# A change to a kernel

A Trainium2 kernel in raw Bass. Each change is traced through the code before it is run; then its result is given, and at the end why.

## The inputs

From the reference program:

~~~python
D_MODEL = 1024
BATCH = 1
SEQ = 256
DEPTH = 2
N_MIXERS = 2
SB_HEADS = 16
SB_HEAD_DIM = D_MODEL // SB_HEADS
SB_BLOCK = 128
RET_HEADS = 4
RET_QK_DIM = D_MODEL // RET_HEADS
RET_V_DIM = 2 * D_MODEL // RET_HEADS
RET_CHUNK = 128
ROPE_BASE = 10000.0
MLP_HIDDEN = 4 * D_MODEL
RMS_EPS = 1e-6
GN_EPS = 1e-6
N_SB_LAYERS = (DEPTH + N_MIXERS - 1) // N_MIXERS
N_RET_LAYERS = DEPTH // N_MIXERS
F32 = jnp.float32
DEPTH_2 = 1
N_META = 16
BLOCK = 128
PAD = BLOCK - N_META
EPS = 1e-6
NEG_INF = -1e30
H_A = 8
DK_A = 128
DV_A = 128
CONV_K = 4
CHUNK = 64
H_B = 8
DH_B = 128
FORGET_BIAS = 2.0
N_KEYS = 128
N_EXPERTS = N_KEYS * N_KEYS
H_P = 8
D_QP = 256
TOPK = 16
PEER_BLOCK = 256
A_QK = H_A * DK_A
A_V = H_A * DV_A
B_W = H_B * DH_B
BRANCH_W = A_V
CONV_CH = 2 * A_QK + A_V
IN_SIZES = (CONV_CH, A_V, H_A, H_A, 3 * B_W, H_B, 2 * D_MODEL)
IN_COLS = 2 * A_QK + 2 * A_V + 2 * H_A + 3 * B_W + H_B + 2 * D_MODEL
_drawn_inputs = setup_inputs
def setup_inputs(seed=0):
    out = dict(first_inputs(seed))
    for name, value in second_inputs(seed + 1).items():
        if name != "x":
            out[name + "_2"] = value
    return out
def setup_inputs(seed=0):
    import zlib
    import numpy as np
    out = dict(_drawn_inputs(seed))
    spreads = {}
    factors = {'norm_mix_2': 4.606,
     'o_norm_a_2': 8.0,
     'q_norm_b_2': 8.0,
     'k_norm_b_2': 8.0,
     'f_bias_2': 4.861,
     'norm_ffn_2': 8.0,
     'peer_wq_2': 4.04,
     'peer_sub_keys_2': 3.98,
     'expert_u_2': 4.446,
     'expert_v_2': 4.003}
    for name, (base, spread) in spreads.items():
        noise = np.random.default_rng([zlib.crc32(name.encode()), seed]).standard_normal(out[name].shape)
        drawn = base * np.exp(spread * noise) if base else spread * noise
        out[name] = jnp.asarray(drawn.astype(out[name].dtype))
    for name, factor in factors.items():
        out[name] = (out[name] * factor).astype(out[name].dtype)
    return out
~~~

## The kernel

This version passes the check below. Parts that the changes do not touch are left out, as marked.

~~~python
from contextlib import ExitStack
import numpy as np
import concourse.bass as bass
from concourse import mybir
F32 = mybir.dt.float32
F32R = mybir.dt.float32r
I32 = mybir.dt.int32
U32 = mybir.dt.uint32
ALU = mybir.AluOpType
ACT = mybir.ActivationFunctionType
AX = mybir.AxisListType.X
P = 128
D = 1024
KD = D // P
S = 256
NT = S // P
META = 16
SM = META + S
# ... lines 19 to 21 left out
H2, DH = 8, 128
HG = 4
CONV_K = 4
CONV_CH = 3 * H2 * DH
KEYS, TOPK, PEER_H = 128, 16, 8
EPS = 1e-6
BANK = 512
# ... lines 29 to 31 left out
NUV = 16
EARLY = 9
# ... lines 34 to 41 stand in the diff
ROWS_K = BLK // BANK
LN_EXP = "natural_log_exp_and_others"
TILES = [(0, META), (META, P), (META + P, P)]
# ... lines 45 to 60 left out
    at = np.cumsum([0, CONV_CH, D, H2, H2, CONV_CH, H2, 2 * D])
# ... lines 62 to 77 left out
    where, at = {}, 0
# ... lines 79 to 88 left out
    before = (p < f)
# ... lines 90 to 112 left out
def vectors(a):
    conv = a["conv_w_2"][0].reshape(CONV_K, CONV_CH // P, P).transpose(2, 1, 0).reshape(P, -1)
# ... lines 115 to 123 left out
    rows = {"g_final": a["g_final"], "g_peer": a["norm_ffn_2"][0]}
# ... lines 125 to 129 left out
        self.sem, self.start, self.total = nc.alloc_semaphore(name), {}, 0
# ... lines 131 to 133 left out
    def at(self, stage, k):
        return self.start[stage] + k
class Steps:
    def __init__(self, nc, name):
        self.sem, self.n = nc.alloc_semaphore(name), 0
# ... lines 139 to 145 left out
COLS = (("mlp_up0", 16), ("ret_qk", 8), ("mlp_up1", 16), ("conv", 12), ("branch_b", 4), ("queries", 8))
STREAM = (("sb_v", 4), ("sb_qk", 8), ("sb_out", 4), ("mlp_up0", 16), ("mlp_down0", 16), ("ret_qk", 8), ("ret_vg", 16),
# ... lines 148 to 153 stand in the diff
TURNED = (("sb", 8), ("mlp0", 8), ("ret", 8), ("ret_out", 8), ("mlp1", 8), ("mixer", 8), ("peer", 8))
HALF_BLOCKS = [(name, s, sub) for name, n in (("fa_qkv", 12), ("delta_z", 4), ("gates", 8), ("branch_a", 4))
# ... lines 156 to 160 left out
FILL_AT = {(g, p): len(CONV_FILLS) + sum(len(x) for x in DELTA_POINTS[:g]) + i for g in range(2) for i, p in enumerate(DELTA_POINTS[g])}
# ... lines 162 to 168 left out
ROW_BUFFER, ROW_TURN, ROW_PRIOR = [], [], []
# ... lines 170 to 183 left out
class Program:
    def __init__(self, nc, ins, out, where):
        self.nc, self.ins, self.out, self.where = nc, ins, out, where
        self.pe, self.dve, self.act, self.pool, self.sp = nc.tensor, nc.vector, nc.scalar, nc.gpsimd, nc.sync
        self.memory()
        self.signals()
    def place(self, name, shape, dt=F32):
        n = 4 * int(np.prod(shape[1:]))
        t = self.nc.alloc_sbuf_tensor_at(name, shape, dt, offset=self.top)
        self.top += (n + 31) // 32 * 32
        self.most = max(self.most, self.top)
        return t
    def place_constants(self, group):
        t = self.place("sb_" + group, [P, self.ins["constants_" + group].shape[1]])
        for name, (rows, at, n) in self.where[group].items():
            self.C[name] = t[0:rows, at:at + n]
        return t
    def memory(self):
        nc = self.nc
        self.top = self.most = (nc.sbuf_base + 63) // 32 * 32
        self.C = {}
        self.psum = nc.alloc_psum_tensor("banks", [P, 8 * BANK], F32)
# ... lines 206 to 236 left out
        self.top = stage
# ... lines 238 to 244 left out
        self.top = stage
# ... lines 246 to 249 left out
        self.top = stage
# ... lines 251 to 256 left out
        self.top = after_always
        self.lam = self.place("lam", [P, 10, SM])
# ... lines 259 to 264 left out
        self.top = max(self.top, mlp_end)
        self.hg = self.place("h_gained", [P, NT, D])
        self.meta_rows = self.place("meta_normed", [META, D])
        self.top = delta
# ... lines 269 to 272 left out
        for old, new in (("dkb", "dM"), ("dgam", "dB")):
# ... lines 274 to 279 left out
            kept = self.place(old, [P, HG, SM])
            self.top = max(self.top, end)
            self.d_kb, self.d_gam = (kept, None) if old == "dkb" else (self.d_kb, kept)
        at = self.top
        self.d_states = self.place("dS", [P, 2, HG * P])
        self.top = at
# ... lines 286 to 290 left out
        self.d_ktail = self.place("dkt", [P, 3, HG * P])
        self.d_bv = self.place("dbv", [P, 3, HG * P])
        after_delta = self.top
        self.top = delta
        self.y = [self.place("gates0", [P, KD, S]), None]
        self.fa_x = self.place("fa_x", [P, 2, NT, SM])
        self.fa_p = self.place("fa_p", [P, 5, P])
        self.fa_v = self.place("fa_v", [P, 3, H2 * P])
        self.fa_stat = self.place("fa_stat", [P, H2, 3, NT])
        at = self.top
        self.fa_sq = self.place("fa_sq", [P, 2, H2, SM])
        after_sq, self.top = self.top, at
        self.branch = [[self.place(f"branch_{n}0", [P, KD, S], F32R) for n in ("hi", "lo")]]
        self.top = max(self.top, after_sq, after_delta)
        at = self.top
# ... lines 306 to 311 stand in the diff
        self.tokens = self.place("tokens", [P, NT, D])
        self.scores = self.place("key_scores", [P, NT, 2 * PEER_H * KEYS])
        self.queries = self.place("queries", [P, 2, 2, S])
        self.pick_from = self.place("pick_from", [P, 2 * KEYS])
        rest = self.top
        self.pick_rest = self.place("pick_rest", [P, 2 * KEYS])
        self.top = rest
# ... lines 319 to 330 left out
        self.index = self.place("index", [P, UNITS, TOPK], I32)
# ... lines 332 to 336 left out
        self.top = slots
# ... lines 338 to 341 left out
        self.top = after_h
# ... lines 343 to 345 left out
    def signals(self):
# ... lines 347 to 362 left out
        self.st, at = {}, 0
# ... lines 364 to 397 left out
        self.h_normed, self.tokens_ready = nc.alloc_semaphore("h_normed"), nc.alloc_semaphore("tokens_ready")
# ... lines 399 to 408 left out
        (self.sb_log, self.sb_kept, self.sb_capped, self.sb_out_hi) = (
            nc.alloc_semaphore("sb_" + n) for n in ("log_made", "kept", "capped", "out_hi"))
# ... lines 411 to 420 left out
        (self.small_hi_made, self.small_lo_made, self.small_done, self.lam_exp_b, self.lam_exp_a, self.lam_y, self.lam_soft,
         self.lam_cum, self.lam_eg, self.lam_tail, self.lam_ready, self.tok_turned, self.tok_ready) = (
            nc.alloc_semaphore(n) for n in (
                "small_hi", "small_lo", "small_rows", "lam_exp_b", "lam_exp_a", "lam_y", "lam_soft", "lam_cum", "lam_eg",
                "lam_tail", "lam_ready", "tok_turned", "tok_ready"))
        self.conv_silu = nc.alloc_semaphore("conv_silu")
        self.conv_moved = nc.alloc_semaphore("conv_padded")
        self.rms_sq, self.rms_sums, self.rms_read, self.rms_ready, self.rms_scaled = (
            s(n) for n in ("rms_squares", "rms_sums", "rms_read", "rms_roots", "rms_scaled"))
        for name, squares, n in (("conv", 8, 8), ("outs", 2, 12)):
            self.rms_sq.plan(name, squares)
            for signal in (self.rms_sums, self.rms_read, self.rms_ready, self.rms_scaled):
# ... lines 433 to 439 stand in the diff
        for group in range(2):
            for n, k in names.items():
                self.d[n].plan(group, k)
        self.first_query = len(HALF_BLOCKS) // 2 + 1
# ... lines 444 to 450 stand in the diff
        self.merged_hi = nc.alloc_semaphore("merged_hi")
        self.v_in = [nc.alloc_semaphore(f"last_v_landed{j}") for j in range(APART)]
        self.first_half = len(HALF_BLOCKS) // 2 + 2
        self.keyed, self.scored = nc.alloc_semaphore("key_products"), nc.alloc_semaphore("key_scores_moved")
        self.uv_in = [nc.alloc_semaphore(f"uv_landed{j}") for j in range(NUV)]
        (self.indexed, self.neg_top, self.gate_exp, self.dots, self.gelu, self.coefs, self.diags, self.added, self.final) = (
            nc.alloc_semaphore(n) for n in ("indices", "neg_top", "gate_exp", "dots", "gelu", "coefs", "diagonals", "rows_added",
# ... lines 458 to 460 left out
    def bank(self, b, width=BANK):
        return self.psum[:, b * BANK:b * BANK + width]
    def banks(self, first, n, width=BANK):
        return self.psum[:, first * BANK:(first + n) * BANK].rearrange("p (b n) -> p b n", b=n)[:, :, 0:width]
    def sync_blocks(self):
        w, own = self.ins["weights"], N_BLOCKS - AHEAD
        for b in range(own):
            if b == own - 1:
                self.sp.wait_ge(self.rows_done.sem, self.rows_done.at("mix_out", 4))
                self.sync_ahead(own)
# ... lines 471 to 476 stand in the diff
    def sync_ahead(self, b):
        j = b - (N_BLOCKS - AHEAD)
        self.sp.dma_start(self.ahead[j][:, :], self.ins["weights"][b]).then_inc(self.ahead_full[j], 16)
# ... lines 480 to 484 left out
    def scalar_split(self, b):
# ... lines 486 to 492 left out
        for p in range(PARTS):
            f = slice(p * n, (p + 1) * n)
            self.act.activation(self.w_hi[b % SLOTS][:, f], raw[:, f], ACT.Copy).then_inc(self.hi_made, 1)
    def vector_split(self, b, parts=range(PARTS)):
# ... lines 497 to 499 left out
        for p in parts:
            f = slice(p * n, (p + 1) * n)
            self.dve.wait_ge(self.hi_made, PARTS * b + p + 1)
            self.dve.tensor_tensor(self.w_lo[b % SLOTS][:, f], self.landing(b)[0][:, f], self.w_hi[b % SLOTS][:, f],
                                   ALU.subtract).then_inc(self.lo_made, 1)
    def gpsimd_split(self, b, p):
# ... lines 506 to 509 left out
        self.pool.tensor_tensor(self.w_lo[b % SLOTS][:, f], self.landing(b)[0][:, f], self.w_hi[b % SLOTS][:, f],
                                ALU.subtract).then_inc(self.lo_made, 1)
# ... lines 512 to 1095 left out
    def scalar_retention(self):
# ... lines 1097 to 1100 left out
        for hd in range(RET_H):
            for gate, dst, func, put in ((0, self.ret_v, ACT.Copy, self.ret_v_put), (1, self.ret_g, ACT.Silu, self.ret_g_put)):
# ... lines 1103 to 1106 left out
                for t in range(NT):
                    act.activation(dst[:, t, self.head_columns(hd)], self.bank(4 + 2 * gate + t), func,
                                   scale=self.rstd[:, t:t + 1]).then_inc(put, 1)
# ... lines 1110 to 1285 left out
        for name, roots, sums, made in (("mixer", self.mixer_root, self.mixer_sum, self.mixer_sums), ("final", self.rstd, self.final_sum, self.final_sums)):
# ... lines 1287 to 1319 left out
        for _ in range(n):
            self.pe.matmul(self.bank(bank, 3 * P), self.C["ones"][:, :], self.t_now[:, 0:3 * P], start=True, stop=True)
    def scalar_mixer_norm(self):
        self.act.wait_ge(self.turned.sem, self.turned.at("mixer", 4))
        self.act.activation(self.junk_a[:, 0:S], self.bank(2, S), ACT.Copy).then_inc(self.roots_moved.sem, 1)
        for k in range(KD):
            self.act.wait_ge(self.pieces_scaled, k + 2)
            self.act.activation(self.x[0][:, k, META:SM], self.piece_scaled(k), ACT.Copy).then_inc(self.turned_hi.sem, 1)
    def vector_mixer_norm(self):
        dve = self.dve
        dve.wait_ge(self.turned_hi.sem, self.turned_hi.at("mixer", 1))
        dve.tensor_tensor(self.x[1][:, :, 0:META], self.meta_scaled(), self.x[0][:, :, 0:META], ALU.subtract).then_inc(self.turned_lo.sem, 1)
        dve.wait_ge(self.small_hi_made, 1)
        dve.tensor_tensor(self.small[1][:, :, :], self.C["small"].rearrange("p (k n) -> p k n", k=KD), self.small[0][:, :, :],
                          ALU.subtract).then_inc(self.small_lo_made, 1)
        dve.wait_ge(self.turned_lo.sem, self.turned_lo.at("mixer", 1))
        dve.wait_ge(self.roots_moved.sem, self.roots_moved.at("mixer", 1))
        for k in range(KD + 1):
# ... lines 1338 to 1342 left out
            if k:
                dve.wait_ge(self.turned_hi.sem, self.turned_hi.at("mixer", k + 1))
                dve.tensor_tensor(self.x[1][:, k - 1, META:SM], self.piece_scaled(k - 1), self.x[0][:, k - 1, META:SM],
                                  ALU.subtract).then_inc(self.turned_lo.sem, 1)
        self.vector_split(self.st["mlp_down1"].first + self.st["mlp_down1"].n - 1 + SLOTS)
        for t in range(NT):
            dve.wait_ge(self.rooted.sem, self.rooted.at("final", t + 1))
# ... lines 1350 to 1360 stand in the diff
    def small_rows(self, g):
        return self.bank(6, SM)[32 * g:32 * g + H2, :]
    def tensor_small(self):
        pe = self.pe
        pe.wait_ge(self.small_lo_made, 1)
        for k in range(KD):
            mm = self.product(self.bank(6, SM)[0:SMALL_W, :], [y[:, k, :] for y in self.small], [y[:, k, :] for y in self.x],
                              k == 0, k == KD - 1)
        mm.then_inc(self.small_done, 1)
    def scalar_lam(self, i):
        act, row = self.act, self.row
        if i == 0:
            act.preload_act_table_set(LN_EXP)
            act.wait_ge(self.small_done, 1)
            act.activation(row("u"), self.small_rows(0), ACT.Exp, scale=-1.0).then_inc(self.lam_exp_b, 1)
            act.activation(self.stat[0:H2, 0:1], self.C["a_log"][:, :], ACT.Exp).then_inc(self.lam_exp_a, 1)
        elif i == 2:
            act.wait_ge(self.lam_cum, 1)
            act.activation(row("eG"), row("G"), ACT.Exp).then_inc(self.lam_eg, 1)
            for c, n in TILES:
                act.activation(row("tail")[:, c:c + n], row("G")[:, c:c + n], ACT.Exp, scale=-1.0,
                               bias=row("G")[:, c + n - 1:c + n]).then_inc(self.lam_tail, 1)
# ... lines 1383 to 1406 left out
                scan = dve.tensor_tensor_scan(row("G")[:, c:c + n], ones[:, 0:n], row("g")[:, c:c + n], 0.0, ALU.mult, ALU.add)
# ... lines 1408 to 1416 left out
            step.of(dve.scalar_tensor_tensor(row("nbe"), row("beta"), -1.0, row("eG"), ALU.mult, ALU.mult))
# ... lines 1418 to 1422 left out
            dve.tensor_tensor_scan(row("ncum"), row("u"), row("t"), 0.0, ALU.mult, ALU.add).then_inc(self.lam_ready, 1)
# ... lines 1424 to 1437 left out
    def token_scalar(self, t, j, h):
        o = (4 * t + j) * H2 + h
        return self.tok[0:TILES[t][1], o:o + 1]
# ... lines 1441 to 1453 left out
        act.activation(squares, squares, ACT.Exp, scale=-0.5).then_inc(self.rms_ready.sem, 1)
# ... lines 1455 to 1461 left out
                pe.wait_ge(self.freed_a.sem, self.freed_a.at("conv", s - 2))
# ... lines 1463 to 1474 left out
            pe.wait_ge(self.rms_sq.sem, self.rms_sq.at("conv", c + 1))
            if c < 3:
                pe.wait_ge(self.freed_a.sem, self.freed_a.at("conv", st.n - 2 + c))
            else:
                pe.wait_ge(self.rms_read.sem, self.rms_read.at("conv", c - 2))
# ... lines 1480 to 1482 left out
        pe.wait_ge(self.rms_read.sem, self.rms_read.at("conv", 8))
# ... lines 1484 to 1493 left out
                act.wait_ge(self.cols_done_v.sem, self.cols_done_v.at("conv", s - 3))
# ... lines 1495 to 1514 left out
        act.wait_ge(self.cols_done_v.sem, self.cols_done_v.at("conv", s + 1))
# ... lines 1516 to 1524 left out
            dve.wait_ge(self.freed_a.sem, self.freed_a.at("conv", s + 1))
# ... lines 1526 to 1545 left out
            dve.wait_ge(self.rms_ready.sem, self.rms_ready.at("conv", c + 1))
# ... lines 1547 to 1550 left out
    def each(self, constant, n, at=0):
# ... lines 1552 to 1565 left out
        return sum(len(self.active(l)) for l in range(1, lvl)) + self.active(lvl).index(t) + 1
# ... lines 1567 to 1589 left out
    def scalar_fill(self, i):
        act = self.act
# ... lines 1592 to 1597 stand in the diff
            act.activation(self.spent(0)[:, c // HG, c % HG, :], self.bank(FILL_BANK, S), ACT.Silu).then_inc(self.fill_moved, 1)
        else:
            act.activation(self.y[c // KD][:, c % KD, :], self.bank(FILL_BANK, S), ACT.Copy if c // KD else ACT.Sigmoid).then_inc(self.fill_moved, 1)
# ... lines 1601 to 1607 left out
        if (group, point) in FILL_AT:
# ... lines 1609 to 1613 left out
    def tensor_delta(self, group):
        pe, C, d = self.pe, self.C, self.d
        q, k, v = self.group_qkv(group)
        def wait(name, n):
# ... lines 1618 to 1634 stand in the diff
            tile = slice(c, c + n)
            kk, qk, kt, vt = (self.bank(b)[0:n, :] for b in range(4))
            if t:
                wait("prod_used", t)
            for hh in range(HG):
                mm = pe.matmul(kk[:, hh * n:(hh + 1) * n], k[:, hh, tile], self.d_kb[:, hh, tile], start=True, stop=True)
                if t:
                    mm = pe.matmul(qk[:, hh * n:(hh + 1) * n], k[:, hh, tile], q[:, hh, tile], start=True, stop=True)
            mm.then_inc(d["prod"].sem, 1)
            if t:
                wait("turn_used", t)
# ... lines 1646 to 1648 left out
            mm.then_inc(d["turn"].sem, 1)
            fill(3 + t)
            wait("masked", t + 1)
# ... lines 1652 to 1657 left out
        wait("A", 3)
        for lvl in range(1, 7):
            for t in self.active(lvl):
# ... lines 1661 to 1663 left out
                if lvl > 1:
                    wait("T", self.level_count(lvl - 1, t))
                else:
                    wait("T0", t + 1)
# ... lines 1668 to 1694 left out
        H = [slice(hh * P, (hh + 1) * P) for hh in range(HG)]
        for t, (c, n) in enumerate(TILES):
# ... lines 1697 to 1699 left out
            if t:
                ks = self.bank(0)
# ... lines 1702 to 1704 left out
                mm.then_inc(d["ks"].sem, 1)
                fill(19 + 2 * t)
                wait("rhs", t)
# ... lines 1708 to 1713 left out
            wait("vn", t + 1)
            if t < 2:
# ... lines 1716 to 1718 left out
                mm.then_inc(d["sp"].sem, 1)
# ... lines 1720 to 1730 left out
    def scalar_delta(self, group):
# ... lines 1732 to 1735 left out
        for c, n in TILES:
            act.wait_ge(d["rows_used"].sem, d["rows_used"].at(group, 1))
            act.activation(self.d_gam[0:n, :, c:c + n], self.d_gam[0:n, :, c:c + n], ACT.Exp).then_inc(d["gam"].sem, 1)
        fill(1)
        fill(2)
        for t, (c, n) in enumerate(TILES):
# ... lines 1742 to 1749 stand in the diff
            act.activation(self.of("dA", t), self.bank(4 + t)[0:n, 0:HG * n].rearrange("p (h n) -> p h n", h=HG),
                           ACT.Copy).then_inc(d["A"].sem, 1)
        fill(6)
        fill(7)
        for lvl in range(1, 7):
            for t in self.active(lvl):
                n, i, whole = TILES[t][1], self.level_count(lvl, t), self.whole(lvl, t)
                rows, cols = (P // 2, P // 2) if whole else (n, n)
                act.wait_ge(d["M"].sem, d["M"].at(group, i))
                act.activation(self.of("dM", t)[0:rows, :, 0:n // 2],
                               self.level_bank(t, 0)[0:rows, 0:HG * n // 2].rearrange("p (h n) -> p h n", h=HG), ACT.Copy)
                act.activation(self.of("dT", t)[0:rows, :, 0:cols],
                               self.level_bank(t, 1)[0:rows, 0:HG * cols].rearrange("p (h n) -> p h n", h=HG),
                               ACT.Copy).then_inc(d["M1"].sem, 1)
            fill(6 + 2 * lvl)
            fill(7 + 2 * lvl)
        for t, (c, n) in enumerate(TILES):
# ... lines 1767 to 1771 left out
            act.activation(self.d_vn[0:n, :], self.bank(1)[0:n, :], ACT.Copy).then_inc(d["vn"].sem, 1)
            fill(20 + 2 * t)
        fill(25)
    def vector_delta(self, group):
        dve, d, step = self.dve, self.d, self.v_step
        q, k, v = self.group_qkv(group)
        last = self.d_last
        def wait(name, n):
# ... lines 1780 to 1791 stand in the diff
        if group == 0:
# ... lines 1793 to 1802 stand in the diff
        fill(2)
        dve.wait_ge(step.sem, step.n)
        for t, (c, n) in enumerate(TILES):
# ... lines 1806 to 1808 left out
            wait("prod", t + 1)
            wait("gam", t + 1)
            first = dve.tensor_tensor(at, kk[:, 0:HG * n].rearrange("p (h n) -> p h n", h=HG), self.d_gam[0:n, :, tile], ALU.mult)
            if t == 0:
                first.then_inc(d["prod_used"].sem, 1)
                wait("prod_used", 1)
# ... lines 1815 to 1817 left out
            dve.tensor_tensor(at, at, self.each("earlier", n), ALU.mult).then_inc(d["masked"].sem, 1)
            if t:
                x = self.d_attn[:, t - 1, :].rearrange("p (h n) -> p h n", h=HG)
                dve.tensor_tensor(x, qk[:, :].rearrange("p (h n) -> p h n", h=HG), self.d_gam[0:n, :, tile],
                                  ALU.mult).then_inc(d["prod_used"].sem, 1)
                wait("prod_used", t + 1)
                dve.tensor_tensor(x, x, self.each("not_later", P), ALU.mult).then_inc(d["attn"].sem, 1)
            fill(3 + t)
            wait("masked", t + 1)
            step.of(dve.tensor_tensor(self.of("dTT", t), at, self.each("next", n), ALU.mult))
            dve.wait_ge(step.sem, step.n)
            dve.tensor_tensor(self.of("dTT", t), self.each("ident", n), self.of("dTT", t), ALU.subtract).then_inc(d["T0"].sem, 1)
        fill(6)
        fill(7)
        for lvl in range(1, 7):
            fill(6 + 2 * lvl)
            for t in self.active(lvl):
# ... lines 1835 to 1838 left out
                wait("Z", i)
                wait(*(("T", self.level_count(lvl - 1, t)) if lvl > 1 else ("T0", t + 1)))
                dve.tensor_tensor(tt, tt, pzt, ALU.subtract).then_inc(d["T"].sem, 1)
            fill(7 + 2 * lvl)
        H = [slice(hh * P, (hh + 1) * P) for hh in range(HG)]
        for t, (c, n) in enumerate(TILES):
            St, new = self.d_states[:, 1 - t % 2, :], self.d_states[:, t % 2, :]
            if t:
                ks = self.bank(0)
# ... lines 1848 to 1854 stand in the diff
            ps = self.bank(2)
            if t == 0:
                wait("sp", 1)
# ... lines 1858 to 1860 left out
            if t == 1:
                wait("sp", 2)
                wait("state", 1)
                for hh in range(HG):
                    x = dve.scalar_tensor_tensor(new[:, H[hh]], St[:, H[hh]], last[:, hh, t:t + 1], ps[:, H[hh]], ALU.mult, ALU.add)
# ... lines 1866 to 1868 left out
            wait("po", t)
# ... lines 1870 to 1872 left out
    def gpsimd_delta(self, group):
        pool, d, step = self.pool, self.d, self.g_step
        def wait(name, n):
            pool.wait_ge(d[name].sem, d[name].at(group, n))
        wait("prod_used", 3)
        for lvl in range(1, 7):
            for t in self.active(lvl):
# ... lines 1880 to 1882 left out
                if lvl > 1:
                    wait("M", self.level_count(lvl - 1, t))
                else:
                    wait("A", t + 1)
# ... lines 1887 to 1893 left out
    def tensor_outs(self):
# ... lines 1895 to 1899 left out
        for t, (c, n) in enumerate(TILES):
            for half in range(2):
                ps = self.bank(j)[0:n, :]
                for hh in range(4):
                    tr = pe.transpose(ps[:, hh * P:(hh + 1) * P], v[:, 4 * half + hh, c:c + n], C["ident"][:, :])
# ... lines 1905 to 1911 stand in the diff
                pe.wait_ge(self.rms_read.sem, self.rms_read.at("outs", c - 2))
            self.tensor_sums(self.out_squares(c)[0], c, self.out_squares(c)[1])
# ... lines 1914 to 1931 left out
    def scalar_branch_hi(self, c):
        heads = slice(2 * c, 2 * c + 2)
        self.act.wait_ge(self.rms_scaled.sem, self.rms_scaled.at("outs", 8 + c + 1))
        self.act.activation(self.branch[0][0][:, heads, :], self.delta_outputs()[:, heads, :], ACT.Copy).then_inc(self.branch_hi, 1)
    def vector_branch_lo(self, c):
        heads = slice(2 * c, 2 * c + 2)
        self.dve.wait_ge(self.branch_hi, c + 1)
        self.dve.tensor_tensor(self.branch[0][1][:, heads, :], self.delta_outputs()[:, heads, :], self.branch[0][0][:, heads, :],
                               ALU.subtract).then_inc(self.branch_lo, 1)
    def vector_outs(self):
# ... lines 1942 to 1947 left out
        j = 0
# ... lines 1949 to 1954 stand in the diff
        dve.wait_ge(self.fa_gain, 1)
        for c in range(12):
# ... lines 1957 to 1960 left out
            dve.scalar_tensor_tensor(x, x, gain, self.out_squares(c)[0], ALU.mult, ALU.mult).then_inc(self.rms_scaled.sem, 1)
# ... lines 1962 to 1968 left out
            if c in (3, 6, 10):
# ... lines 1970 to 1981 stand in the diff
                    pe.wait_ge(*self.attended("shifted", "fa", i - 1))
# ... lines 1983 to 1985 left out
                for t in range(NT):
                    mm = self.tensor_pick(self.fa_scores(i, t), "ncum", i, t, META + P * (t + 1), start=False)
# ... lines 1988 to 1991 left out
            if h >= 0:
                pe.wait_ge(*self.attended("weights", "fa", h + 1))
                if h:
# ... lines 1995 to 2002 stand in the diff
                if i == 1:
# ... lines 2004 to 2006 left out
            if 0 <= h < H2:
# ... lines 2008 to 2010 left out
                for t in range(NT):
                    for j in range(t + 2):
                        c, n = TILES[j]
# ... lines 2014 to 2026 left out
    def fa_values(self, t, tiles):
        return self.bank(6)[:, t * P:(t + tiles) * P]
    def scalar_forgetting(self):
        act, fs = self.act, self.fa_stat
        for i in range(H2 + 3):
# ... lines 2032 to 2038 left out
            if h >= 0:
                act.wait_ge(*self.attended("outputs", "fa", h + 1))
                act.activation(self.branch[1][0][:, h, 0:S], self.spent(1)[:, h // HG, h % HG, :], ACT.Copy).then_inc(self.branch_hi, 1)
# ... lines 2042 to 2130 left out
    def tensor_experts(self):
# ... lines 2132 to 2185 left out
        for n in range(FIRST_ROWS, UNITS * TOPK):
# ... lines 2187 to 2189 left out
    def scored_at(self, s, t):
        return (t + 3 if s == 0 else NT * (s + 1) + t + 1)
# ... lines 2192 to 2201 stand in the diff
            f = slice(D + half * BANK, D + (half + 1) * BANK)
            mm = pe.matmul(self.bank(2 * t + half), self.diag[:, k, :], self.uv[ROW_BUFFER[n]][:, f],
                           start=(u < NT and k == 0), stop=(u >= UNITS - NT and k == TOPK - 1), skip_group_check=True)
            if n == UNITS * TOPK - 1 and half == 0:
# ... lines 2206 to 2209 left out
    def scalar_experts(self):
        act, st = self.act, self.st["queries"]
        self.scalar_squares("peer", self.tokens[:, 1, :])
        def scored(s):
            act.wait_ge(self.keyed, s + 2)
            for t in range(NT):
                act.wait_ge(self.rooted.sem, self.rooted.at("peer", t + 1))
                act.activation(self.scores[:, t, s * 2 * KEYS:(s + 1) * 2 * KEYS], self.bank(SCORE_BANK[s])[:, t * 2 * KEYS:(t + 1) * 2 * KEYS],
                               ACT.Copy, scale=self.rstd[:, t:t + 1]).then_inc(self.scored, 1)
        def first_scored(j, t):
            act.wait_ge(self.keyed, j + 1)
            act.wait_ge(self.rooted.sem, self.rooted.at("peer", t + 1))
            act.activation(self.scores[:, t, j * KEYS:(j + 1) * KEYS], self.bank(SCORE_BANK[j])[:, t * KEYS:(t + 1) * KEYS], ACT.Copy,
                           scale=self.rstd[:, t:t + 1]).then_inc(self.scored, 1)
        for s in range(st.n):
# ... lines 2225 to 2227 left out
            act.activation(self.queries[:, s % 2, 1, :], self.query_bank(s, 1), ACT.Copy).then_inc(self.freed_a.sem, 1)
# ... lines 2229 to 2255 left out
        act.wait_ge(self.coefs, sum(len(x) for x in GROUPS[:u]) + g + 1)
# ... lines 2257 to 2365 left out
    def vector_dots(self, u, k0, k1):
        dve, t = self.dve, u % NT
        for k in range(k0, k1):
            n = u * TOPK + k
            rows = self.uv[ROW_BUFFER[n]][:, 0:D]
# ... lines 2371 to 2379 left out
        dve.wait_ge(self.gelu, sum(len(x) for x in GROUPS[:u]) + g + 1)
# ... lines 2381 to 2410 left out
    def sync_program(self):
        sp = self.sp
        sp.dma_start(self.h[:, :, :], self.ins["x"].rearrange("o (t p) d -> p (o t) d", p=P)).then_inc(self.x_landed, 16)
        self.sync_blocks()
        rows = self.out.rearrange("o (t p) d -> t p (o d)", p=P)
# ... lines 2416 to 2431 left out
        for group in range(2):
# ... lines 2433 to 2452 left out
        for group in range(2):
# ... lines 2454 to 2475 left out
        for group in range(2):
# ... lines 2477 to 2482 left out
    def gpsimd_program(self):
# ... lines 2484 to 2487 left out
        self.gpsimd_retention()
        self.gpsimd_meta()
# ... lines 2490 to 2495 stand in the diff
        self.tensor_program()
# ... lines 2497 to 2510 left out
    for group, names in groups.items():
# ... lines 2512 to 2524 left out
~~~

## The check

Each version is built for the chip and then run in the instruction-level simulator with its race detector on. The run must end, and the outputs must be finite and agree with the reference within bounds. A version can fail by a data race, a semaphore race, a deadlock, NaN or inf, wrong values, a read of memory that it has not written, or a refusal by the build. The simulator fills memory that was never written with NaN and refuses most reads of bytes that still belong to an earlier tile.

## Change 1, to the kernel above

~~~diff
--- before.py
+++ after.py
@@ -34,8 +34,9 @@
 AHEAD = 4
 FIRST_ROWS = 4
 APART = 2
+ALONE = 12
 UNITS = PEER_H * NT
-GROUPS = [((0, 4), (4, 8), (8, 16))] + [((0, 8), (8, 16))] * (UNITS - 4) + [((0, 4), (4, 8), (8, 12), (12, 16))] * 2 + [((0, 4), (4, 8), (8, 10), (10, 12), (12, 14), (14, 15), (15, 16))]
+GROUPS = [((0, 4), (4, 8), (8, 16))] + [((0, 8), (8, 16))] * (UNITS - 4) + [((0, 4), (4, 8), (8, 12), (12, 16))] * 2 + [((0, 4), (4, 8), (8, 10), (10, ALONE)) + tuple((k, k + 1) for k in range(ALONE, TOPK))]
 NEG = -1.0e30
 QUARTER = P // 4
 COLS_W = BLK // KD
@@ -148,6 +149,8 @@
           ("ret_out", 8), ("mlp_up1", 16), ("mlp_down1", 16), ("conv", 12), ("fa_qkv", 12), ("delta_z", 4),
           ("gates", 8), ("branch_a", 4), ("branch_b", 4), ("mix_out", 4), ("queries", 8))
 N_BLOCKS = sum(n for _, n in STREAM)
+CONV_AT = sum(n for _, n in STREAM[:10])
+SPREAD_AT = (CONV_AT + 9, CONV_AT + 12 + 8)
 HALVES = {"sb_v": 2, "sb_out": 2, "mlp_down0": 2, "ret_out": 2, "mlp_down1": 2, "mix_out": 2}
 SQUARES = (("sb", 1, 1), ("mlp0", 1, 1), ("ret", 1, 1), ("mlp1", 1, 1), ("meta", 1, 0), ("peer", 1, 1))
 ROOTS = (("sb", 2), ("ret", 2), ("meta", 1), ("mixer", 2), ("final", 2), ("peer", 2))
@@ -306,6 +309,9 @@
         self.branch.append([self.place(f"branch_{n}1", [P, KD, SM], F32R) for n in ("hi", "lo")])
         self.top = at
         self.fa_qkv = self.place("fa_qkv", [P, 3 * H2, SM])
+        at = self.top
+        self.d_rows = self.place("drows", [P, HG, 2, SM])
+        self.top = at
         self.y[0], self.y[1] = self.place("gates_a", [P, KD, S]), self.y[0]
         self.top = before_mixer
         self.t_peer = self.place_constants("peer")
@@ -433,7 +439,7 @@
                 signal.plan(name, n)
         self.gates_b = nc.alloc_semaphore("second_gates")
         self.rows_spread = nc.alloc_semaphore("rows_spread")
-        names = {"rows": 3, "rows_used": 3, "gam": 3, "prod": 3, "prod_used": 3, "turn": 3, "turn_used": 3, "masked": 3, "attn": 2,
+        names = {"rows_used": 3, "gam": 3, "prod": 3, "prod_used": 3, "turn": 3, "turn_used": 3, "masked": 3, "attn": 2,
                  "back": 3, "A": 3, "T0": 3, "B": 13, "M": 15, "M1": 15, "Z": 15, "T": 15, "ks": 2,
                  "rhs": 2, "pv": 3, "vn": 3, "sp": 2, "po": 2, "state": 2, "out": 2}
         self.d = {n: s("d_" + n) for n in names}
@@ -444,7 +450,7 @@
         self.half_made, self.fill_moved = nc.alloc_semaphore("halves_made"), nc.alloc_semaphore("half_blocks_moved")
         self.z_gated = nc.alloc_semaphore("z_gated")
         self.fa_turned, self.fa_gain = nc.alloc_semaphore("fa_v_turned"), nc.alloc_semaphore("fa_gain")
-        self.fa_v_put = nc.alloc_semaphore("fa_v_put")
+        self.fa_v_put = nc.alloc_semaphore("fa_v_cleared_and_put")
         self.branch_hi = nc.alloc_semaphore("branch_hi_made")
         self.branch_lo = nc.alloc_semaphore("branch_lo_made")
         self.y_gated, self.merged = nc.alloc_semaphore("branches_gated"), nc.alloc_semaphore("branches_added")
@@ -471,6 +477,8 @@
                 self.sync_ahead(own + 1)
             if b >= SLOTS:
                 self.sp.wait_ge(self.lo_made, PARTS * (b - SLOTS + 1))
+            if b in SPREAD_AT:
+                self.sync_spread(SPREAD_AT.index(b))
             self.sp.dma_start(self.raw[b % SLOTS][:, :], w[b]).then_inc(self.block_full[b % SLOTS], 16)
         self.sync_ahead(own + 2)
         self.sync_ahead(own + 3)
@@ -1350,11 +1358,26 @@
             dve.tensor_scalar(self.h[:, t, :], self.hg[:, t, :], self.rstd[:, t:t + 1], None, ALU.mult).then_inc(self.h_normed, 1)
     def row(self, name):
         return self.lam[0:H2, self.LAM.index(name), :]
-    LAM = ("beta", "G", "nbe", "tail", "eG", "ncum", "y", "t", "u", "g")
+    LAM = ("nbe", "tail", "beta", "G", "eG", "ncum", "y", "t", "u", "g")
+    SPREAD = 16 * 2 * HG
+    def sync_spread(self, group):
+        sp, beta, eg, kept = self.sp, self.LAM.index("beta"), self.LAM.index("eG"), self.LAM.index("ncum") + 1
+        if group == 0:
+            sp.wait_ge(self.lam_ready, 1)
+            sp.wait_ge(self.lam_eg, 1)
+            sp.wait_ge(self.h_normed, NT)
+        else:
+            sp.wait_ge(self.d["rows_used"].sem, self.d["rows_used"].at(0, 3))
+        for hh in range(HG):
+            h = group * HG + hh
+            sp.dma_start(self.d_rows[:, hh], self.lam[h:h + 1, None, beta:beta + 2, :].to_broadcast([1, P, 2, SM])).then_inc(self.rows_spread, 16)
+            sp.dma_start(self.lam[:, kept + hh, :], self.lam[h:h + 1, None, eg, :].to_broadcast([1, P, SM])).then_inc(self.rows_spread, 16)
+    def rows_landed(self, group):
+        return self.rows_spread, 16 + (group + 1) * self.SPREAD
     def scalar_spread(self):
+        at = self.LAM.index("ncum")
         self.act.wait_ge(self.lam_ready, 1)
-        for j in range(1, 4):
-            self.act.dma_start(self.lam[j * QUARTER:j * QUARTER + H2, 0:6, :], self.lam[0:H2, 0:6, :]).then_inc(self.rows_spread, 16)
+        self.act.dma_start(self.lam[QUARTER:QUARTER + H2, at, :], self.lam[0:H2, at, :]).then_inc(self.rows_spread, 16)
     def tensor_pick(self, out, name, h, quarter, width, start=True):
         at = slice(quarter * QUARTER, quarter * QUARTER + H2)
         return self.pe.matmul(out, self.C["pick"][at, h * P:(h + 1) * P], self.lam[at, self.LAM.index(name), 0:width], start=start, stop=True)
@@ -1592,6 +1615,8 @@
         name, s, sub, b = self.fill(i)
         c = 2 * s + sub
         act.wait_ge(*self.fill_made(i))
+        if name == "gates" and c == 0:
+            act.wait_ge(self.d["rows_used"].sem, self.d["rows_used"].at(1, 3))
         if name == "fa_qkv":
             act.activation(self.fa_qkv[:, c, :], self.bank(FILL_BANK, SM), ACT.Copy).then_inc(self.fill_moved, 1)
         elif name == "delta_z":
@@ -1618,17 +1643,9 @@
             pe.wait_ge(d[name].sem, d[name].at(group, n))
         def fill(point):
             self.fill_point(self.tensor_fill, group, point)
-        if group == 0:
-            pe.wait_ge(self.rows_spread, 16 * 3)
-        for j, name in enumerate(("G", "beta", "eG")):
-            if j:
-                wait("rows_used", j)
-            for hh in range(HG):
-                h = group * HG + hh
-                mm = self.tensor_pick(self.bank(hh, SM), name, h, hh, SM)
-            mm.then_inc(d["rows"].sem, 1)
+        for j in range(3):
             fill(j)
-        wait("rows_used", 3)
+        wait("rows_used", 2)
         if group == 0:
             pe.wait_ge(self.conv_silu, self.st["conv"].n)
         for t, (c, n) in enumerate(TILES):
@@ -1742,8 +1759,8 @@
             act.wait_ge(d["turn"].sem, d["turn"].at(group, t + 1))
             for hh in range(HG):
                 h, f = group * HG + hh, slice(hh * P, (hh + 1) * P)
-                act.activation(self.d_ktail[0:n, t, f], self.bank(2)[0:n, f], ACT.Copy, scale=self.token_scalar(t, 3, h))
-                made = act.activation(self.d_bv[0:n, t, f], self.bank(3)[0:n, f], ACT.Copy, scale=self.token_scalar(t, 0, h))
+                act.activation(self.d_ktail[0:n, t, f], self.bank(2)[0:n, f], ACT.Copy, scale=self.token_scalar(t, 1, h))
+                made = act.activation(self.d_bv[0:n, t, f], self.bank(3)[0:n, f], ACT.Copy, scale=self.token_scalar(t, 2, h))
             made.then_inc(d["turn_used"].sem, 1)
             fill(3 + t)
             act.wait_ge(d["back"].sem, d["back"].at(group, t + 1))
@@ -1780,12 +1797,12 @@
             dve.wait_ge(d[name].sem, d[name].at(group, n))
         def fill(point):
             self.fill_point(self.vector_fill, group, point)
-        rows = self.banks(0, HG, SM)
-        wait("rows", 1)
+        beta, rows = self.d_rows[:, :, 0, :], self.lam[:, self.LAM.index("ncum") + 1:, :]
+        dve.wait_ge(*self.rows_landed(group))
         for t, (c, n) in enumerate(TILES):
             for hh in range(HG):
-                g = dve.tensor_scalar(self.d_gam[0:n, hh, c:c + n], self.bank(hh)[0:n, c:c + n],
-                                      self.token_scalar(t, 1, group * HG + hh), 0.0, ALU.subtract, ALU.min)
+                g = dve.tensor_scalar(self.d_gam[0:n, hh, c:c + n], self.d_rows[0:n, hh, 1, c:c + n],
+                                      self.token_scalar(t, 3, group * HG + hh), 0.0, ALU.subtract, ALU.min)
                 if (t, hh) != (2, HG - 1):
                     step.of(g)
         g.then_inc(d["rows_used"].sem, 1)
@@ -1793,10 +1810,10 @@
             for i in CONV_FILLS:
                 self.vector_fill(i)
         fill(0)
-        wait("rows", 2)
-        dve.tensor_tensor(self.d_kb[:, :, :], k, rows, ALU.mult).then_inc(d["rows_used"].sem, 1)
+        if group == 0:
+            dve.wait_ge(self.rms_scaled.sem, self.rms_scaled.at("conv", 8))
+        dve.tensor_tensor(self.d_kb[:, :, :], k, beta, ALU.mult).then_inc(d["rows_used"].sem, 1)
         fill(1)
-        wait("rows", 3)
         for t, (c, n) in enumerate(TILES):
             step.of(dve.tensor_copy(last[:, :, t:t + 1], rows[:, :, c + n - 1:c + n]))
         dve.tensor_tensor(self.d_qe[:, :, :], q[:, :, META:SM], rows[:, :, META:SM], ALU.mult).then_inc(d["rows_used"].sem, 1)
@@ -1848,7 +1865,7 @@
                 wait("ks", t)
                 wait("turn_used", 3)
                 for hh in range(HG):
-                    x = dve.scalar_tensor_tensor(self.d_rhs[:, H[hh]], ks[:, H[hh]], self.token_scalar(t, 2, group * HG + hh),
+                    x = dve.scalar_tensor_tensor(self.d_rhs[:, H[hh]], ks[:, H[hh]], self.token_scalar(t, 0, group * HG + hh),
                                                  self.d_bv[:, t, H[hh]], ALU.mult, ALU.add)
                 x.then_inc(d["rhs"].sem, 1)
                 fill(19 + 2 * t)
@@ -1905,7 +1922,7 @@
                 tr.then_inc(self.fa_turned, 1)
                 j += 1
         self.tensor_fill(BETWEEN_FILLS[0])
-        pe.wait_ge(self.fa_v_put, 6)
+        pe.wait_ge(self.fa_v_put, 1 + 6)
         for c in range(12):
             pe.wait_ge(self.rms_sq.sem, self.rms_sq.at("outs", 1 if c < 4 else 2))
             if c >= 3:
@@ -1949,6 +1966,8 @@
         for t, (c, n) in enumerate(TILES):
             for half in range(2):
                 dve.wait_ge(self.fa_turned, j + 1)
+                if t == 0:
+                    dve.wait_ge(self.fa_v_put, 1 + j)
                 dve.tensor_copy(self.fa_v[0:n, t, half * 512:half * 512 + 512], self.bank(j)[0:n, :]).then_inc(self.fa_v_put, 1)
                 j += 1
         self.vector_fill(BETWEEN_FILLS[0])
@@ -1970,12 +1989,19 @@
                 self.vector_fill(self.OUT_FILLS[{3: 3, 6: 7, 10: 10}[c]])
         for c in range(2, 4):
             self.vector_branch_lo(c)
+    def gpsimd_clear(self):
+        pool = self.pool
+        pool.wait_ge(self.d["out"].sem, self.d["out"].at(1, 2))
+        for t in range(NT):
+            pool.memset(self.fa_p[:, 2 * t, :], 0.0)
+        pool.memset(self.fa_v[:, 0, :], 0.0).then_inc(self.fa_v_put, 1)
     def tensor_forgetting(self):
         pe, C = self.pe, self.C
         q, k = self.fa_qkv[:, 0:H2, :], self.fa_qkv[:, H2:2 * H2, :]
         for i in range(H2 + 2):
             if i < H2:
                 if i == 0:
+                    pe.wait_ge(*self.rows_landed(1))
                     pe.wait_ge(self.rms_read.sem, self.rms_read.at("outs", 12))
                     pe.wait_ge(self.rms_scaled.sem, self.rms_scaled.at("outs", 8))
                 if i >= 2:
@@ -1995,8 +2021,7 @@
                     pe.wait_ge(*self.attended("outputs", "fa", h))
                 for t in range(NT):
                     for j in range(t + 2):
-                        n = TILES[j][1]
-                        mm = pe.matmul(self.fa_values(t, 1), self.fa_v[0:n, j, h * P:(h + 1) * P], self.fa_p[0:n, 2 * t + j, :],
+                        mm = pe.matmul(self.fa_values(t, 1), self.fa_v[:, j, h * P:(h + 1) * P], self.fa_p[:, 2 * t + j, :],
                                        start=(j == 0), stop=(j == t + 1))
                 mm.then_inc(self.attention["values"].sem, 1)
             if 1 <= i <= H2:
@@ -2192,10 +2217,10 @@
     def tensor_row(self, n):
         pe, u, k = self.pe, n // TOPK, n % TOPK
         t = u % NT
-        if n == UNITS * TOPK - 1:
+        if u == UNITS - 1 and k >= ALONE:
             pe.wait_ge(self.diags, n + 1)
         elif k % 2 == 0:
-            pe.wait_ge(self.diags, n + 1 + int(k < TOPK - 2 or u < UNITS - 1))
+            pe.wait_ge(self.diags, n + 2)
         if n >= UNITS * TOPK - APART:
             pe.wait_ge(self.v_in[n - (UNITS * TOPK - APART)], 16)
         for half in range(2):
@@ -2490,6 +2515,7 @@
         self.gpsimd_between()
         for group in range(2):
             self.gpsimd_delta(group)
+        self.gpsimd_clear()
         self.gpsimd_experts()
     def build(self):
         self.sync_program()
~~~

### Trace

1. The hunks, in order.
 - `ALONE`/`GROUPS`: the last unit's groups; semaphore `diags` in use.
 - `CONV_AT`, `SPREAD_AT`: block indices on the sync queue.
 - `d_rows` [P,4,2,272], placed after `fa_qkv` at the address of `gates_a`.
 - `rows` signal removed; `fa_v_put` renamed.
 - `sync_blocks` calls `sync_spread`.
 - `LAM` reordered; `sync_spread`, `rows_landed`; `scalar_spread` cut to one DMA.
 - `scalar_fill`: wait before the first `gates` write.
 - `tensor_delta`: picks into banks 0-3 removed.
 - Token indices 3,0,1,2 become 1,2,3,0.
 - `vector_delta` reads SBUF rows in place of PSUM.
 - `fa_v_put` waits; `gpsimd_clear`; full 128-partition value matmuls.
 - `tensor_row` waits.

2. Groups. UNITS = 16, and the list lengths are 1+12+2+1 = 16. The last unit becomes (0,4),(4,8),(8,10),(10,12),(12,13),(13,14),(14,15),(15,16). At u=15, k=10 PE waits `diags` n+2 and rows 10 and 11 are one group. From k=12 each row waits n+1. Other units end in pairs, so k=14 waits n+2 = 16 rows of that unit. `coefs` and `gelu` counts come from `len(x)` of GROUPS, so they follow. Closed.

3. Stream positions. STREAM[:10] is 4+8+4+16+16+8+16+8+16+16 = 112, so conv starts at 112. SPREAD_AT is (121, 132): conv block 9 and `fa_qkv` block 8. N_BLOCKS is 168 and the loop runs to 163, so both are reached.

4. Source and target of the spread. New slots: nbe 0, tail 1, beta 2, G 3, eG 4, ncum 5, y 6, t 7, u 8, g 9. `kept` = 6, so hh 0..3 fills slots 6..9 on all partitions. Sources are slots 2, 3 and 4 of partition h. No DMA writes a slot another DMA reads. Are y, t, u, g still needed? The last scan `row("ncum"), row("u"), row("t")` increments `lam_ready`, which SP waits for; the G scan over `g` precedes it. The later ACT reads shown use only G. eG comes from ACT, and `lam_eg` is waited for. Closed.

5. Legality of the DMA. The source [1,P,2,SM] takes its partition from dim 0 (one partition), then a step-0 dim of 128 inside the row. The Trainium skill's DMA rules say partitions come from dim 0 alone and a source may repeat, so the bytes addressed are right. The target is [P,2,SM]: 128 partitions, same element count. The leading size-1 dim must be accepted by the builder; nothing printed shows otherwise. The second DMA, [1,P,SM] to [P,SM], has the same form.

6. Count of `rows_spread`. The ACT DMA adds 16; group 0 adds 8 × 16 = 128; `rows_landed(0)` = 16+128 = 144, and `rows_landed(1)` = 272. Can group 1 increments satisfy 144 early? SP waits `rows_used.at(0, 3)` first, which DVE gives only after seeing 144. So 144 means every one of the nine DMAs. Closed.

7. Overwriting in group 1. `d_rows` is read by the gam ops and kb; lam slots 6-9 by the `last` copies and qe. qe is the last of these in DVE's strict FIFO and carries `rows_used` 3. SP rewrites only after it.

8. `d_rows` memory. Its 4·2·272·4 = 8704 bytes sit on `gates_a` (8·256·4 = 8192). The first gate write waits `rows_used.at(1, 3)`, and later gate writes follow on ACT. Earlier tenants: `h_normed` at NT covers the read of `hg`. The other placements are left out. The tail is 512 bytes longer than `gates_a`; the space total cannot be formed.

9. Could that wait deadlock? `gates` c=0 is half block 24+8 = 32. It must come in group 1 or later; `CONV_FILLS` and `DELTA_POINTS` are left out. In group 1 DVE reaches rows_used 3 without any wait on PE rows. Likewise SP's block 132 feeds half blocks 16 and 17, while DVE reaches `rows_used.at(0, 3)` after the conv fills and fills 0 and 1. The printed lines show no cycle. At block 121 SP needs lam, which is made ahead of conv's end; the interleaving is left out.

10. Removed PE picks. Waits that went with them: `rows_spread` 48, `rows` 1..3, `rows_used` 1..3. PE now waits `rows_used` 2 before prod, which covers `d_kb`. Does PE miss anything from the third? It covered DVE's reading of PSUM banks 0-3, which no longer occurs. `d_qe` is read only for outputs, after `wait("masked", t + 1)`, which DVE issues after qe. Scaled k and q: DVE waits `rms_scaled.at("conv", 8)` before kb, so `rows_used` 2 carries it. Previous users of banks 0-3 are released by `freed_a` up to 12 and `rms_read` 8.

11. Does DVE now start group 1 too early over `d_gam`/`d_kb`, which share bytes with dB/dM? DVE in group 0 waited all 15 `Z` and finally `po` 2, and PE's po follows `vn` 3. PE readers of dB and dM are therefore finished, as are the ACT moves before `vn`. Group 0: DVE's scaling waits `rms_ready` 8, hence after PE's sums. Tokens are read by gam with no wait in this function; the writer's lines are left out, though DVE waits conv's `freed_a` and lam precedes it. Nothing found.

12. Token indices. The four rows turned were beta, G, nbe, tail and are now nbe, tail, beta, G. ktail uses tail=1, bv beta=2, gam G=3, rhs nbe=0. These agree with turning slots 0..3 by index; the turning lines are left out.

13. Partition copies. Only ncum is now wanted off partition 0: `tensor_pick(..., "ncum", i, t, ...)` with t = 0, 1 uses quarters 0 and 1. `scalar_spread` fills partitions 32-39, and PE waits `rows_landed(1)`. Quarters 2 and 3 have no reader printed. Closed.

14. Full value matmuls. Tile j=0 has 16 rows, so rows 16-127 must be finite in `fa_v[:, 0]` and in `fa_p` 0 and 2 (2t+j at j=0). `gpsimd_clear` zeroes exactly fa_p 0, 2 and fa_v tile 0, all SBUF, legal for Pool. The j=1 and j=2 tiles already had 128 rows. The delta tiles sharing those bytes are finished at `out` (1,2), after `po` 2.

15. Order of the clear. DVE's j=0 copy waits `fa_v_put` 1, which only Pool can have raised; j=1 waits 2, needing Pool and copy 0. Tiles 1 and 2 are not cleared. PE waits 7 before any forgetting work, so `fa_p` writers come after. The two fa_p memsets precede the counted one on every Q7 core; each core takes its own instructions in order and completion needs all eight, so the single increment covers all three. Pool waits here only for DVE's group 1, which needs Pool only for delta steps already issued. Closed.

16. DVE operands: `d_rows[:, :, 0, :]` is [P,4,272] like k, and `lam[:, 6:, :]` is [P,4,272] sliced META:SM for q. All start at partition 0. Legal.

17. Weighing. No fault is established. What remains is unprinted: the fill schedule against the two new waits, other tenants of `d_rows`, the size-1 dim in the DMA. The riskiest new access is SP's rewriting of `d_rows` and lam slots 6-9 for group 1, closed by `rows_used.at(0, 3)`. The forecast is a pass.

Verdict before the run: it passes the check (chance of passing: 75 in 100).

### Result

The version passed the check. It also gave the right result on a Trainium2 chip.

## Why change 1 passed

A near version failed with a data race:

~~~text
RaceCondition: Single-core race (core 0)
READ(conv_out_100) without proper synchronization with prior op WRITE(conv_out_100) which is DVE instruction #625, but this READ is only synchronized with DVE instructions through #619.
[cut]
~~~

From that version to this one (the hunks that bear on the fault; 8 others are left out):

~~~diff
--- before.py
+++ after.py
@@ -1810,4 +1811,6 @@
                 self.vector_fill(i)
         fill(0)
+        if group == 0:
+            dve.wait_ge(self.rms_scaled.sem, self.rms_scaled.at("conv", 8))
         dve.tensor_tensor(self.d_kb[:, :, :], k, beta, ALU.mult).then_inc(d["rows_used"].sem, 1)
         fill(1)
~~~

The place most easily broken is `vector_delta`'s read of `k` for `d_kb`, which must follow the conv scalings of the same buffer. The change deletes `wait("rows", 2)` there. In the kernel before the change, that wait reached back through PE: PE made rows 2 only after `wait("rows_used", 1)`, whose increment sits on the last gam operation, later on the DVE queue than the conv scalings. It therefore ordered the scalings before the read.

With the PE picks gone, only DVE queue order is left. The rule comes from a skill page: the Trainium skill's VectorE page says queue order and the DRAIN do not make a same-engine read-after-write safe. The checker's message fits the same rule, if its reader is a DVE operation.

This version supplies the order directly: `dve.wait_ge(self.rms_scaled.sem, self.rms_scaled.at("conv", 8))`, in group 0, ahead of `dve.tensor_tensor(self.d_kb[:, :, :], k, beta, ALU.mult)`. The later read of `q` for `d_qe` stands behind it too.

The near version lacked those two lines. Its message reports a read of `conv_out_100` against DVE write #625, with DVE known only through #619. The reader is not named; likely it is the `d_kb` product.

The page measured one intervening DVE operation as enough to remove stale data, and twelve gam operations stand between. Whether the near version would fail on a chip is not run.

The trace in hindsight. Step 10 decided it by quoting "DVE waits `rms_scaled.at("conv", 8)` before kb", but it used that line for PE's operands. It listed the removed `rows` waits without seeing that `rows` 2 had ordered DVE's own scalings before DVE's read. Step 17 named the SP rewrite as riskiest; the near run points to the read of `k`.

Step 13, "Only ncum is now wanted off partition 0", is false: heads occupy lam partitions 0 to 7, and step 4's copies are read on all partitions.

Steps 8, 9, 11 and 12 leaned on left-out lines. The pass settles, for the simulator, the fill schedule, the tenants of `d_rows` and the size-1 leading dim. The separate chip run shows a right result there, not the absence of every race.

To carry over. When cross-engine waits are removed because their data moved elsewhere, check which same-engine read-after-write they also ordered, and look for a direct wait on the producer's semaphore before that read.
